# A change to a kernel

A Trainium2 kernel in raw Bass. Each change is traced through the code before it is run; then its result is given, and at the end why.

## The inputs

From the reference program:

~~~python
D_MODEL = 1024
BATCH = 1
SEQ = 512
DEPTH = 2
DEC_BATCH = 8
DEC_SEQ = 1
PAST_LEN = 4096
PAGE_SIZE = 128
N_EVEN = (DEPTH + 1) // 2
N_ODD = DEPTH // 2
POOL_WINDOWS = (2, 4, 8, 16)
POOL_GROUPS = len(POOL_WINDOWS)
POOL_WIDTH = D_MODEL // 2
POOL_GW = POOL_WIDTH // POOL_GROUPS
POOL_BUF = max(POOL_WINDOWS) - 1
MLSTM_HEADS = 4
MLSTM_WIDTH = D_MODEL // 2
MLSTM_HEAD_DIM = MLSTM_WIDTH // MLSTM_HEADS
MLSTM_CHUNK = 128
MIX_WIDTH = POOL_WIDTH + MLSTM_WIDTH
IN_AB = POOL_WIDTH + 4 * MLSTM_WIDTH + 2 * MLSTM_HEADS
S5_GROUP_WIDTH = 16
S5_GROUPS = D_MODEL // S5_GROUP_WIDTH
S5_STATE = 64
S5_CHUNK = 128
S5_DT_MIN = 1e-3
S5_DT_MAX = 1e-1
MOE_GROUPS = 4
MOE_EXPERTS_PER_GROUP = 8
MOE_EXPERTS = MOE_GROUPS * MOE_EXPERTS_PER_GROUP
MOE_TOP_K = 2
MOE_HIDDEN = 256
RMS_EPS = 1e-6
kernel_name = 'hybrid_pool_mlstm_s5_hmoe_step'
~~~

The reference program's inputs, by name, type and shape:

~~~text
x_prompt: float32 [1, 512, 1024]
x_sample: float32 [8, 1, 1024]
state_pool: float32 [1, 8, 15, 512]
state_mlstm_c: float32 [1, 8, 4, 128, 128]
state_mlstm_n: float32 [1, 8, 4, 128]
state_mlstm_m: float32 [1, 8, 4]
state_s5_re: float32 [1, 8, 64, 64]
state_s5_im: float32 [1, 8, 64, 64]
norm_mix: float32 [2, 1024]
norm_ffn: float32 [2, 1024]
norm_final: float32 [1024]
w_in_ab: float32 [1, 1024, 2568]
b_gates: float32 [1, 8]
pool_w: float32 [1, 4, 128, 128]
pool_scale: float32 [1, 512]
w_out_ab: float32 [1, 1024, 1024]
s5_lam_re: float32 [1, 64, 64]
s5_lam_im: float32 [1, 64, 64]
s5_log_step: float32 [1, 64]
s5_b_re: float32 [1, 64, 64, 16]
s5_b_im: float32 [1, 64, 64, 16]
s5_c_re: float32 [1, 64, 16, 64]
s5_c_im: float32 [1, 64, 16, 64]
s5_d: float32 [1, 1024]
w_glu: float32 [1, 1024, 2048]
moe_w_group: float32 [2, 1024, 4]
moe_b_group: float32 [2, 4]
moe_w_expert: float32 [2, 1024, 32]
moe_b_expert: float32 [2, 32]
moe_w_gate: float32 [2, 32, 1024, 256]
moe_w_up: float32 [2, 32, 1024, 256]
moe_w_down: float32 [2, 32, 256, 1024]
~~~

## The kernel

This version passes the check below. Parts that the changes do not touch are left out, as marked.

~~~python
from contextlib import ExitStack
from math import pi
import numpy as np
import concourse.bass as bass
from concourse import mybir
F32 = mybir.dt.float32
I32 = mybir.dt.int32
ALU = mybir.AluOpType
ACT = mybir.ActivationFunctionType
AX = mybir.AxisListType.X
P = 128
D = 1024
KC = D // P
SEQ = 512
NS = 8
NT = SEQ + NS
TILES = SEQ // P
ROWS = [P] * TILES + [NS]
# ... lines 19 to 28 left out
E = 32
CAP = 64
ROUNDS = -(-NT // CAP)
EP = E // 2
# ... lines 33 to 40 left out
for _name, _n in [("ident", P), ("before", P), ("ones", P), ("causal", P), ("window", 4 * NS),
# ... lines 42 to 46 left out
def constants():
# ... lines 48 to 54 left out
    put("ones", np.ones((P, P), np.float32))
# ... lines 56 to 104 left out
ORDER = (0, 1, 2, TILES, TILES - 1)
# ... lines 106 to 109 left out
ROUTED += [("tr", 4), ("pos", 3), ("lg", 4), ("pos", 4), ("total", 0)]
def routed(l, *job):
    return len(ROUTED) * l + ROUTED.index(job) + 1
# ... lines 113 to 141 left out
def bass_hybrid_step(nc, T):
    ctx = ExitStack()
    with ctx:
        sems = {}
        def sem(name):
            if name not in sems:
                sems[name] = ctx.enter_context(nc.semaphore(name))
            return sems[name]
        arena = ctx.enter_context(nc.sbuf_tensor("arena", [P, ARENA], F32))
        idx_list = ctx.enter_context(nc.sbuf_tensor("idx_list", [P, EP], I32))
        idx_dest = ctx.enter_context(nc.sbuf_tensor("idx_dest", [P, EP], I32))
        idx_now = ctx.enter_context(nc.sbuf_tensor("idx_now", [P, 4], I32))
        idx_back = ctx.enter_context(nc.sbuf_tensor("idx_back", [P, 10], I32))
        most = ctx.enter_context(nc.sbuf_tensor("most", [P, 2], I32))
# ... lines 156 to 176 left out
        ident, before, ones, causal = const("ident"), const("before"), const("ones"), const("causal")
        X = place(X_AT, 5, D)
# ... lines 179 to 193 left out
        ohw, ids, ohp = small(5, 2, E), small(5, 2, E), small(5, 2, E)
        first, me, hit = small(E), small(E), small(2, E)
        OH, PRE, both = small(5, E), small(5, E), small(E)
# ... lines 197 to 200 left out
        cntmax = small(1)
# ... lines 202 to 212 left out
        WL = small(EP)
        empty = small(EP)
# ... lines 215 to 265 left out
        OHR = [[place(A + 17536 + P * q, P) for q in range(10)],
# ... lines 267 to 335 left out
        def tile_rows(a, i):
            return a[0:ROWS[i], i, :]
# ... lines 338 to 344 left out
        def first_slots(step, g, l, k):
            t = ORDER[k]
            n = ROWS[t]
# ... lines 348 to 350 left out
            for j in range(2):
                hot = OHR[l][5 * j + t][0:n].rearrange("p (e s) -> p e s", e=2)
# ... lines 353 to 363 left out
        def combined_order(l):
            return range(5) if l else ORDER
# ... lines 366 to 382 left out
        def list_slot(l, b):
            return role(l, ROWS_ROLE)[:, b, 0:E]
        def total_slot(l):
            return role(l, SMALL_ROLE)[:, 0, P:P + E]
# ... lines 387 to 390 left out
        def _(sp):
# ... lines 392 to 479 left out
            def experts(l):
                def turns(r):
                    def pair(p, i):
                        n = 2 * p + E * r
                        for s in range(2):
                            sp.wait_ge(sem(f"gu_done_{l}"), n + s + 1)
                            load_gate_up(l, 2 * (p + SLOTS[l]) + s, i, s)
                        for b in range(2):
                            sp.wait_ge(sem(f"down_done_{l}"), n + b + 1)
                            load_down(l, p + SLOTS[l], i, b)
                    if not isinstance(r, int):
# ... lines 491 to 494 left out
                    if l == 0 or not isinstance(r, int):
# ... lines 496 to 500 left out
                    if l == 0:
                        with sp.Fori(0, EP - 1) as p:
                            pair(p, 0)
                    else:
                        with sp.Fori(0, 4) as k:
                            for i in range(3):
                                pair(3 * k + i, i)
                        pair(12, 0)
# ... lines 509 to 514 left out
                for k, t in enumerate(combined_order(l)):
                    for j in range(2):
                        at = NT * j + P * t
                        load(YG[l][t][j][0:ROWS[t]], yd[l][at:at + ROWS[t]], f"yg_in_{t}")
                    if l and k == 0:
                        load(GB, T["norms"][4], "norm_in")
                sp.wait_ge(sem("most_ready"), l + 1)
                n = sp.value_load(most[0:1, l:l + 1], min_val=0, max_val=NT)
                with sp.If(n > CAP):
                    with sp.Fori(1, ROUNDS) as r:
# ... lines 525 to 542 left out
            sp.wait_ge(sem("v_ready"), EP)
# ... lines 544 to 571 left out
            sp.wait_ge(sem("routed"), routed(1, "main", 4))
            for s in range(2):
                load_gate_up(1, 4 + s, 2, s)
            sp.wait_ge(sem("routed"), routed(1, "lg", 4))
# ... lines 576 to 589 left out
        def _(pe):
# ... lines 591 to 602 left out
            for i in range(5):
                n = ROWS[i]
# ... lines 605 to 686 left out
            numerator(0)
            project(19)
            numerator(1)
            numerator(2)
            for g in range(4):
                pe.wait_ge(sem("pool_mixed"), g + 1)
                ring.wait_free(pe, "pw", g)
                o = slot("pw", g)
                for b in range(2):
                    mm = pe.matmul(o[:, b, 0:HALF], PW[:, g], DT[:, g, b * HALF:(b + 1) * HALF], start=True, stop=True)
                full(mm)
            numerator(3)
            for c in range(TILES):
                ring.wait_emptied(pe, "num", c)
                ring.wait_free(pe, "hT", c)
                o = slot("hT", c)
                transposes(("hT", c), [(o[:, 0, h * P:(h + 1) * P], HM[:, c, h]) for h in range(H)])
            pe.wait_ge(sem("w_out_in"), 16)
            for g in range(4):
                ring.wait_emptied(pe, "pw", g)
            ring.wait_emptied(pe, "hT", TILES - 1)
            def sample_product(o, x, w):
                for k0 in range(0, KC, 4):
                    for b in range(2):
                        for q in range(4):
                            kc = k0 + q
# ... lines 713 to 718 stand in the diff
                    assert ROUTED[emitted[0]] == job
                    emitted[0] += 1
                    mm.then_inc(sem("routed"), 1)
                def first_use(n):
                    ring.wait_emptied(pe, *ROLES[l][n])
                def main(k, *between):
                    if k < 2:
                        first_use(k)
                    else:
                        pe.wait_ge(sem("x_tile"), 10 * l + k - 1)
                    o = main_slot(l, k)
                    i = ORDER[k]
                    if i == TILES:
                        if l == 0:
                            pe.wait_ge(sem("mlstm_parts"), 4)
                        done(sample_product(o, x, w), "main", k)
                        return
                    for q in range(4):
                        b, k0 = q // 2, 4 * (q % 2)
                        if k == 0:
                            w_ready(q)
                        for kc in range(k0, k0 + 4):
                            mm = pe.matmul(o[:, b, :], tokens_of(kc, i), w[:, kc, b * 512:(b + 1) * 512],
                                           start=kc == 0, stop=kc == KC - 1)
                        if q < len(between):
                            for what, kk in between[q]:
                                what(kk)
                    done(mm, "main", k)
                def transpose(k):
                    i = ORDER[k]
                    n = ROWS[i]
# ... lines 750 to 753 left out
                    pe.wait_ge(sem("x_tile"), 10 * l + k + 1)
                    o = role(l, ROWS_ROLE)
                    for kc in range(KC):
                        mm = pe.transpose(o[:, kc // 4, (kc % 4) * P:(kc % 4) * P + n], X[0:n, i, kc * P:(kc + 1) * P],
                                          ident[0:n, 0:n])
                    done(mm, "tr", k)
                def logits(k):
                    n = ROWS[ORDER[k]]
                    if k == 0:
                        first_use(SMALL_ROLE)
                    else:
                        pe.wait_ge(sem("lg_read"), 5 * l + k)
                    pe.wait_ge(sem("tr_copied"), 5 * l + k + 1)
                    o = role(l, SMALL_ROLE)
                    for kc in range(KC):
                        mm = pe.matmul(o[0:n, 0, 0:36], HTB[l][k % 2][:, kc, 0:n], WR[l][:, kc], start=kc == 0,
                                       stop=kc == KC - 1)
                    done(mm, "lg", k)
                def position(k):
                    t = ORDER[k]
                    n = ROWS[t]
                    pe.wait_ge(sem("chosen"), 5 * l + k + 1)
                    if k in (1, 2):
                        pe.wait_ge(sem("ranked"), 5 * l + 1)
                    o = pos_slot(l, k)[0:n]
                    mm = pe.matmul(o, before[0:n, 0:n], OH[0:n, t], start=True, stop=k == 0)
                    if k:
# ... lines 781 to 793 stand in the diff
                main(3)
                main(4, [(transpose, 2)], [(logits, 2), (transpose, 3)], [(logits, 3), (position, 1), (position, 2)])
# ... lines 796 to 827 stand in the diff
                    kc = 4 * b + q
                    mm = pe.transpose(ps[:, b, q * P:(q + 1) * P], XG[l][half][:, kc * P:(kc + 1) * P], ident)
                mm.then_inc(sem(f"xt_done_{l}"), 1)
            def experts(l):
                def turns(r):
                    if not isinstance(r, int):
                        pe.wait_ge(sem(f"lists_{l}"), 3 * r + 1)
                        for b, what in enumerate((ids, ohw)):
                            for q in range(10):
                                mm = pe.matmul(ps[:, b, 0:E], OHR_AGAIN[l][q], what[:, q % 5, q // 5], start=q == 0,
                                               stop=q == 9)
                            mm.then_inc(sem(f"list_done_{l}"), 1)
                    if isinstance(r, int):
                        pe.wait_ge(sem("most_ready"), l + 1)
                    else:
                        pe.wait_ge(sem(f"lists_{l}"), 3 * r + 3)
                    pe.sem_inc(sem("marks"), 1)
                    def tokens(p, half, b):
                        pe.wait_ge(sem(f"xg_in_{l}_{half}"), 8 * (p - half) + 128 * r + 16 * half)
                        transpose_tokens(l, half, b)
                    def hidden(p, s):
                        pe.wait_ge(sem(f"act_ready_{l}"), 2 * p + E * r + s + 3)
                        pe.transpose(ps[:, 4 + s, 0:P], ACTB[l][s], ident).then_inc(sem(f"at_done_{l}"), 1)
                    def loads(i):
                        return -(-(EP - i) // SLOTS[l])
                    def down(p, i, lap):
                        pe.wait_ge(sem(f"at_ready_{l}"), 2 * p + E * r + 2)
                        pe.wait_ge(sem(f"y_ready_{l}"), 2 * p + E * r + 2)
                        for b in range(2):
                            if l == 0:
                                pe.wait_ge(sem(f"wd_in_{l}_{b}"), 16 * lap + 256 * r + 16)
                            elif b == 0:
                                pe.wait_ge(sem(f"wd_in_{l}_{i}"), 32 * lap + 32 * loads(i) * r + 32)
                            for f in range(2):
                                for s in range(2):
                                    mm = pe.matmul(ps[CAP * s:CAP * s + CAP, 6 + b, :], AT[l][s][:, CAP * f:CAP * f + CAP],
                                                   WD[l][i][b][:, 2 * s + f], start=f == 0, stop=f == 1)
                            mm.then_inc(sem(f"down_done_{l}"), 1)
                    def pair(p, half, i, lap, follows=True):
                        for s in range(2):
                            pe.wait_ge(sem(f"wgu_in_{l}_{i}_{s}"), 16 * lap + 16 * loads(i) * r + 16)
                            pe.wait_ge(sem(f"xt_ready_{l}"), 2 * p + E * r + 2)
                            for kc in range(KC):
                                for f in range(2):
                                    mm = pe.matmul(ps[CAP * f:CAP * f + CAP, 2 + s, 0:256],
                                                   XT[l][:, kc, CAP * s:CAP * s + CAP],
# ... lines 874 to 879 stand in the diff
                                mm = pe.transpose(pick_slot(t), PICK[l][:, t], ident)
                            mm.then_inc(sem("picks_by_pe"), 1)
                        for s in range(2):
                            hidden(p, s)
                            if follows:
                                tokens(p + 1, 1 - half, s)
                        down(p, i, lap)
                        if l == 0 and isinstance(r, int):
                            pe.wait_ge(sem("v_ready"), p + 1)
                            pe.wait_ge(sem("m_copied"), p + 1)
                            for j in range(2):
                                for ri in range(2):
                                    mm = pe.transpose(ps[:, 4 + j, P * (1 + ri):P * (2 + ri)],
                                                      (VR, VI)[ri][half][:, j].rearrange("p l c -> p (l c)"),
                                                      ident)
                            mm.then_inc(sem("m_turned"), 1)
                    if not isinstance(r, int):
# ... lines 897 to 903 stand in the diff
                            pe.wait_ge(sem("most_ready"), l + 1)
                            most_rows = pe.value_load(most[0:1, l:l + 1], min_val=0, max_val=NT)
# ... lines 906 to 914 stand in the diff
                        for p in range(12, EP):
                            pair(p, p % 2, p % 3, p // 3, follows=p < EP - 1)
                    if isinstance(r, int):
                        order = combined_order(l)
                        def stored(k):
                            t = order[k]
                            pe.wait_ge(sem(f"yg_in_{t}"), 32 * l + 32)
                            m = ROWS[t]
                            for b in range(2):
                                pe.matmul(last_slot(k)[0:m, b, :], ident[0:m, 0:m],
                                          YG[l][t][1][0:m, 512 * b:512 * b + 512], start=True, stop=False)
                        def picked(k):
                            t = order[k]
                            m = ROWS[t]
                            for b in range(2):
                                mm = pe.matmul(last_slot(k)[0:m, b, :], PICK[l][:, t, 0:m], YL[l][:, b], start=False, stop=True)
                            mm.then_inc(sem("picks_by_pe"), 1)
                        pe.wait_ge(sem("picks_by_act"), 2 * l + 1)
                        stored(0)
                        pe.wait_ge(sem(f"y_ready_{l}"), E + 2)
                        pe.wait_ge(sem("picks_by_act"), 2 * l + 2)
                        picked(0)
                        for k in range(1, 5):
                            if k == 3 and l == 0:
                                pe.wait_ge(sem("m_copied"), 17)
                            if k == 4:
                                pe.wait_ge(sem(f"combined_{l}"), 1)
# ... lines 942 to 951 left out
                with pe.If(n > CAP):
                    drained()
                    with pe.Fori(1, ROUNDS) as r:
# ... lines 955 to 1037 left out
            def glu(i, kcs=range(KC)):
                o = slot("gl", 0, i)
                n = ROWS[i]
# ... lines 1041 to 1104 left out
        def _(act):
            a = nc.scalar
            chain = [0]
            def step(ins):
                chain[0] += 1
                ins.then_inc(sem("act_steps"), 1)
                act.wait_ge(sem("act_steps"), chain[0])
# ... lines 1112 to 1198 left out
            def router(l, gate):
                n = 2 * l + 1
                def squares(k):
# ... lines 1202 to 1204 left out
                    tile_squares(act, n, ORDER[k], HB[l][k % 3], k)
                def turned(k):
                    act.wait_ge(sem("routed"), routed(l, "tr", k))
                    m = ROWS[ORDER[k]]
# ... lines 1209 to 1211 left out
                def normal(k):
                    i = ORDER[k]
# ... lines 1214 to 1217 left out
                    act.dma_start(hd[i * P:i * P + ROWS[i], :], buf[0:ROWS[i]]).then_inc(sem("h_out"), 16)
# ... lines 1219 to 1227 left out
                for k in range(2):
                    gate(k)
                    look_at(k)
                    tile_root(act, n, ORDER[k], k)
# ... lines 1232 to 1234 left out
                tile_root(act, n, ORDER[2], 2)
                look_at(3)
                normal(2)
                tile_root(act, n, ORDER[3], 3)
# ... lines 1239 to 1245 left out
                tile_root(act, n, ORDER[4], 4)
                normal(4)
                act.wait_ge(sem("softmax_args"), l + 1)
# ... lines 1249 to 1253 left out
            def experts(l):
                def turns(r):
                    if isinstance(r, int):
                        step(a.activation(warm, ident[:, 0:1], ACT.Silu))
                    act.sem_inc(sem("marks"), 1)
                    def pair(p, last=False):
                        n = 2 * p + E * r
                        for s in range(2):
                            act.wait_ge(sem(f"gu_done_{l}"), n + s + 1)
                            act.wait_ge(sem(f"act_ready_{l}"), n + 2)
                            a.activation(SIL[l][s], ps[:, 2 + s, 0:P], ACT.Silu).then_inc(sem(f"silu_{l}"), 1)
                        if last:
                            act.wait_ge(sem("picks_by_pe"), 6 * l + 1)
                            step(a.copy(PICK[l][:, 0:4].rearrange("p t n -> p (t n)"), ps[:, 0, :]))
                            a.copy(PICK[l][:, 4], pick_slot(4)).then_inc(sem("picks_by_act"), 1)
                            act.wait_ge(sem(f"y_out_{l}_1"), 112)
                            act.wait_ge(sem(f"down_done_{l}"), E)
                            a.activation(YL[l][:, 1], ps[:, 7, :], ACT.Copy, scale=WL[:, EP - 1:EP]
                                         ).then_inc(sem("picks_by_act"), 1)
                    with act.Fori(0, EP - 1) as p:
                        pair(p)
                    if isinstance(r, int):
                        act.wait_ge(sem("most_ready"), l + 1)
                        most_rows = act.value_load(most[0:1, l:l + 1], min_val=0, max_val=NT)
                    pair(EP - 1, isinstance(r, int))
                    act.sem_inc(sem("marks"), 1)
                    if isinstance(r, int):
# ... lines 1281 to 1283 left out
                if l == 0:
                    act.wait_ge(sem("v_ready"), EP)
                    act.wait_ge(sem("m_turned"), EP + 2)
# ... lines 1287 to 1296 left out
                with act.If(n > CAP):
                    with act.Fori(1, ROUNDS) as r:
# ... lines 1299 to 1308 left out
                    if l == 0:
                        done = [14]
                        def again(ins):
                            done[0] += 1
                            ins.then_inc(sem(f"rounds_done_{l}"), 1)
                            act.wait_ge(sem(f"rounds_done_{l}"), done[0])
# ... lines 1315 to 1368 left out
            def gate(ch, k):
                i = ORDER[k] if ch else k
# ... lines 1371 to 1376 left out
                elif ch:
                    act.wait_ge(sem("routed"), routed(1, "main", k))
# ... lines 1379 to 1382 left out
                a.activation(SIG[q % 2][0:ROWS[i]], src, ACT.Sigmoid).then_inc(sem("sig_ready"), 1)
# ... lines 1384 to 1388 left out
        def _(dve):
            v = nc.vector
            chain = [0]
            def step(ins):
                chain[0] += 1
                ins.then_inc(sem("dve_steps"), 1)
                dve.wait_ge(sem("dve_steps"), chain[0])
# ... lines 1396 to 1406 left out
            def ht_out(i):
                take(dve, "ht", i)
                n = ROWS[i]
# ... lines 1410 to 1529 left out
            step(v.tensor_reduce(sden[:, 4:8], prod, AX, ALU.add))
# ... lines 1531 to 1568 left out
            def choose(l, k):
                t = ORDER[k]
                n = ROWS[t]
                one = slice(t, t + 1)
                dve.wait_ge(sem("routed"), routed(l, "lg", k))
                v.scalar_tensor_tensor(LG[0:n, t], role(l, SMALL_ROLE)[0:n, 0, 0:36], rstd[0:n, one], BR[l][0:n],
                                       ALU.mult, ALU.add).then_inc(sem("lg_read"), 1)
                dve.wait_ge(sem("lg_read"), 5 * l + k + 1)
                gl, el = LG[0:n, t, 0:4], LG[0:n, t, 4:36]
                step(v.tensor_reduce(gmax[0:n, one], gl, AX, ALU.max))
                stt(gfirst[0:n], gl, gmax[0:n, one], const("revg")[0:n], ALU.is_equal, ALU.mult)
                step(v.tensor_reduce(gtop[0:n], gfirst[0:n], AX, ALU.max))
# ... lines 1581 to 1583 left out
                for j, top in enumerate((m1, m2)):
                    step(v.tensor_reduce(top[0:n, one], me[0:n], AX, ALU.max))
                    stt(first[0:n], me[0:n], top[0:n, one], const("reve")[0:n], ALU.is_equal, ALU.mult)
                    step(v.tensor_reduce(ET[0:n, j, one], first[0:n], AX, ALU.max))
# ... lines 1588 to 1590 left out
                v.tensor_tensor(OH[0:n, t], ohp[0:n, t, 0], ohp[0:n, t, 1], ALU.add).then_inc(sem("chosen"), 1)
                dve.wait_ge(sem("chosen"), 5 * l + k + 1)
                if k:
                    tt(both if k == 4 else PRE[:, k + 1], PRE[:, k] if k > 1 else OH[:, ORDER[0]], OH[:, t], ALU.add)
                tokid = const("tokid")[0:n].rearrange("p (j t) -> p t j", j=2)[:, t]
                tt(ids[0:n, t], ohp[0:n, t], spread(tokid, E), ALU.mult)
            def rank(l, k):
                t = ORDER[k]
                n = ROWS[t]
                dve.wait_ge(sem("routed"), routed(l, "pos", max(k, 2) if k else 0))
                tt(hit[0:n], ohp[0:n, t], spread_mid(pos_slot(l, k)[0:n], 2), ALU.mult)
                step(v.tensor_reduce(RK[0:n, :, t], hit[0:n], AX, ALU.add))
                ts(OHR[l][t][0:n], const("iota")[0:n], RK[0:n, 0, t:t + 1], None, ALU.is_equal)
                v.tensor_scalar(OHR[l][5 + t][0:n], const("iota")[0:n], RK[0:n, 1, t:t + 1], None, ALU.is_equal
                                ).then_inc(sem("ranked"), 1)
                dve.wait_ge(sem("ranked"), 5 * l + k + 1)
            def recip(l, k):
                i = ORDER[k]
# ... lines 1609 to 1611 left out
            def variance(l, k):
                tile_variance(dve, 2 * l + 1, ORDER[k], k)
            def mixed(k):
                i = ORDER[k]
                dve.wait_ge(sem("routed"), routed(0, "main", k))
                n = ROWS[i]
# ... lines 1618 to 1632 left out
            def sample_of_mlstm():
                dve.wait_ge(sem("kb_in"), 48)
                tt(KB, KB, CS, ALU.mult)
                step(v.tensor_reduce(rs, KB, AX, ALU.add))
                tt(MIX[:, H:2 * H, SEQ:NT], rs.rearrange("p (n h) -> p h n", h=H), Zo[:, :, SEQ:NT], ALU.mult)
                dve.sem_inc(sem("mlstm_parts"), 1)
            def router(l, produce):
# ... lines 1640 to 1642 left out
                choose(l, 0)
                produce(1)
                if l == 0:
                    sample_of_mlstm()
                variance(l, 1)
                recip(l, 1)
                choose(l, 1)
                rank(l, 0)
                produce(2)
                variance(l, 2)
                produce(3)
                recip(l, 2)
                choose(l, 2)
                variance(l, 3)
                recip(l, 3)
                choose(l, 3)
                produce(4)
                dve.sem_inc(sem("x_mixed"), 1)
                rank(l, 1)
                rank(l, 2)
                variance(l, 4)
                rank(l, 3)
                recip(l, 4)
                choose(l, 4)
                tt(gexp, LG[:, :, 0:4], spread(gmax, 4), ALU.subtract)
                tt(dexp, m2, m1, ALU.subtract)
                dve.sem_inc(sem("softmax_args"), 1)
# ... lines 1670 to 1675 stand in the diff
                ts(dsum, dexp, 1.0, None, ALU.add)
                step(v.reciprocal(dsum, dsum))
                tt(pw_[:, 0], dsum, gw, ALU.mult)
                tt(pw_[:, 1], pw_[:, 0], dexp, ALU.mult)
                for j in range(2):
                    tt(ohw[:, :, j], ohp[:, :, j], spread(pw_[:, j], E), ALU.mult)
                dve.sem_inc(sem("weighted"), 1)
# ... lines 1683 to 1692 stand in the diff
                ts(EID, ET, -float(CAP), float(E * CAP), ALU.mult, ALU.add)
                dve.wait_ge(sem(f"list_done_{l}"), 2)
                of_pairs(WL, list_slot(l, 1), step)
                dve.sem_inc(sem(f"lists_{l}"), 1)
            def tokens_out(l, n, b):
                dve.wait_ge(sem(f"xt_done_{l}"), n + b + 5)
                v.tensor_tensor(XT[l][:, 4 * b:4 * b + 4], ps[:, b, :].rearrange("p (k t) -> p k t", k=4),
                                spread(GK[:, l, 4 * b:4 * b + 4], P), ALU.mult).then_inc(sem(f"xt_ready_{l}"), 1)
            def of_pairs(out, src, step):
                step(v.tensor_copy(out[0:CAP], src[0:CAP, 0:E:2]))
                step(v.tensor_copy(out[CAP:P], src[CAP:P, 1:E:2]))
            def rows_of_lists(l, src, step):
                held, second = hit[:, 0, 0:EP], hit[:, 1, 0:EP]
                of_pairs(held, src, step)
                step(v.tensor_scalar(empty, held, 0.0, 65536.0, ALU.is_equal, ALU.mult))
                step(v.tensor_scalar(second, held, NT + 0.5, -float(NT), ALU.is_gt, ALU.mult))
                step(v.scalar_tensor_tensor(held, held, -1.0, empty, ALU.add, ALU.add))
                step(v.tensor_tensor(idx_list[:, :], held, second, ALU.add))
                return held, second
            def experts(l):
                def lists_again(r):
                    n = 26
                    def lstep(ins, k):
                        ins.then_inc(sem(f"list_steps_{l}"), 1)
                        dve.wait_ge(sem(f"list_steps_{l}"), n * r + k - n)
                    at = [17]
                    def nstep(ins):
# ... lines 1720 to 1742 left out
                def turns(r):
                    if not isinstance(r, int):
                        lists_again(r)
                    def pair(p, k, half, follows, last=False):
                        n = 2 * p + E * r
                        for s in range(2):
                            dve.wait_ge(sem(f"silu_{l}"), n + s + 1)
                            v.tensor_tensor(ACTB[l][s], SIL[l][s], ps[:, 2 + s, P:2 * P], ALU.mult
                                            ).then_inc(sem(f"act_ready_{l}"), 1)
                        for s in range(2):
                            dve.wait_ge(sem(f"at_done_{l}"), n + s + 1)
                            v.tensor_copy(AT[l][s], ps[:, 4 + s, 0:P]).then_inc(sem(f"at_ready_{l}"), 1)
                        if follows:
                            for b in range(2):
                                tokens_out(l, n + 2, b)
                        if last:
                            dve.wait_ge(sem(f"y_out_{l}_1"), 112)
                            dve.wait_ge(sem(f"down_done_{l}"), E - 1)
                            v.tensor_scalar(YL[l][:, 0], ps[:, 6, :], WL[:, EP - 1:EP], None, ALU.mult
                                            ).then_inc(sem(f"y_ready_{l}"), 2)
                        else:
                            if not (isinstance(k, int) and isinstance(r, int) and k + r == 0):
                                gone = 16 * k + 128 * r
                                if half and not isinstance(r, int):
                                    gone = gone - 16
                                dve.wait_ge(sem(f"y_out_{l}_{half}"), gone)
                            w = WL[:, bass.ds(p, 1)].broadcast_to((P, 512))
                            for b in range(2):
                                dve.wait_ge(sem(f"down_done_{l}"), n + b + 1)
                                v.tensor_tensor(YE[l][half][:, 512 * b:512 * b + 512], ps[:, 6 + b, :], w, ALU.mult
                                                ).then_inc(sem(f"y_ready_{l}"), 1)
                        if l == 0 and isinstance(r, int):
                            dve.wait_ge(sem("m_turned"), p + 3)
                            v.tensor_copy(M[:, bass.ds(2 * p, 2)].rearrange("p j r n -> p j (r n)"),
                                          ps[:, 4:6, P:3 * P]).then_inc(sem("m_copied"), 1)
                    if not isinstance(r, int):
                        for s in range(2):
                            tokens_out(l, E * r, s)
                    if isinstance(r, int):
# ... lines 1782 to 1790 left out
                    for half in range(2):
                        pair(half, 0, half, True)
                    with dve.Fori(1, E // 4 - 1) as k:
                        for half in range(2):
                            pair(2 * k + half, k, half, True)
                    if isinstance(r, int):
                        dve.wait_ge(sem("most_ready"), l + 1)
                        most_rows = dve.value_load(most[0:1, l:l + 1], min_val=0, max_val=NT)
                    pair(E // 2 - 2, E // 4 - 1, 0, True)
                    pair(E // 2 - 1, E // 4 - 1, 1, False, isinstance(r, int))
                    if isinstance(r, int):
                        nn_ = 2 * l + 2
                        order = combined_order(l)
                        def add_stored(k):
                            t = order[k]
                            m = ROWS[t]
                            dve.wait_ge(sem(f"yg_in_{t}"), 32 * l + 32)
                            step(v.tensor_tensor(X[0:m, t, :], X[0:m, t, :], YG[l][t][0][0:m], ALU.add))
                        def add_last(k):
                            t = order[k]
                            m = ROWS[t]
# ... lines 1812 to 1845 left out
                with dve.If(n > CAP):
                    with dve.Fori(1, ROUNDS) as r:
# ... lines 1848 to 1944 left out
            def gated(ch, k):
                i = ORDER[k] if ch else k
                q = 5 * ch + k
                n = ROWS[i]
                if ch:
                    dve.wait_ge(sem("routed"), routed(1, "main", k))
# ... lines 1951 to 1983 left out
        def _(pool):
            g_ = nc.gpsimd
            chain = [0]
            def step(ins):
                chain[0] += 1
                ins.then_inc(sem("pool_steps"), 1)
                pool.wait_ge(sem("pool_steps"), chain[0])
# ... lines 1991 to 2069 left out
            def experts(l):
                pool.wait_ge(sem("x_tile"), 10 * l + 5)
                for k in range(4):
                    pool.wait_ge(sem("ranked"), 5 * l + k + 1)
                    first_slots(step, g_, l, k).then_inc(sem("first_held"), 1)
                    pool.wait_ge(sem("first_held"), 5 * l + k + 1)
                pool.wait_ge(sem("kz_out"), 48)
                pool.wait_ge(sem("h_out"), 80 * l + 80)
                def matrices(p, half, t):
                    done = [0]
                    def mul_add(out, a, b, c, d, op, tmp):
                        for o, x, y, f in ((out, a, b, ALU.mult), (tmp, c, d, ALU.mult), (out, out, tmp, op)):
                            done[0] += 1
                            g_.tensor_tensor(o, x, y, f).then_inc(sem("matrix_steps"), 1)
                            pool.wait_ge(sem("matrix_steps"), 12 * t + done[0])
# ... lines 2085 to 2099 left out
                def turns(r):
                    pool.wait_ge(sem(f"lists_{l}"), 3 * r + 2)
                    pool.sem_inc(sem("marks"), 1)
                    def gather(p, half):
                        t = p + 16 * r
                        now = idx_now[:, half:half + 1]
                        pool.wait_ge(sem(f"xt_done_{l}"), 2 * t + 2)
                        pool.sem_inc(sem("marks"), 1)
                        g_.tensor_copy(now, idx_list[:, bass.ds(p, 1)]).then_inc(sem(f"idx_{l}"), 1)
                        pool.wait_ge(sem(f"idx_{l}"), t)
                        pool.sem_inc(sem("marks"), 1)
                        g_.indirect_dma_start(out=XG[l][half], out_offset=None, in_=hd,
                                              in_offset=bass.IndirectOffsetOnAxis(ap=now, axis=0),
                                              bounds_check=NT - 1, oob_is_err=False
                                              ).then_inc(sem(f"xg_in_{l}_{half}"), 16)
                    def scatter(p, half):
                        now = idx_now[:, 2 + half:3 + half]
                        pool.wait_ge(sem(f"y_ready_{l}"), 2 * p + E * r + 4)
                        pool.sem_inc(sem("marks"), 1)
                        g_.tensor_copy(now, idx_dest[:, bass.ds(p, 1)]).then_inc(sem(f"idx_dest_{l}"), 1)
                        pool.wait_ge(sem(f"idx_dest_{l}"), p + EP * r + (1 if isinstance(r, int) else 0))
                        pool.sem_inc(sem("marks"), 1)
                        g_.indirect_dma_start(out=yd[l], out_offset=bass.IndirectOffsetOnAxis(ap=now, axis=0),
                                              in_=YE[l][half], in_offset=None,
                                              bounds_check=2 * NT - 1, oob_is_err=False
                                              ).then_inc(sem(f"y_out_{l}_{half}"), 16)
                    def build(p, half):
                        if l == 0 and isinstance(r, int):
                            matrices(p, half, p)
# ... lines 2129 to 2134 stand in the diff
                        pool.wait_ge(sem("stored"), 16 * 7)
                        pool.wait_ge(sem("s5_in"), 96)
                        step(g_.tensor_scalar(CIN[1], CIN[1], -1.0, None, ALU.mult))
                    build(0, 0)
# ... lines 2139 to 2149 stand in the diff
                        scatter(EP - 1, 1)
                        for s in range(2):
                            pool.wait_ge(sem(f"y_out_{l}_{s}"), 128 * r + 128 - 16 * s)
                        pool.sem_inc(sem("marks"), 1)
                        for j in range(2):
                            if j:
                                pool.wait_ge(sem(f"more_in_{l}"), 160 * r - 80)
                                pool.sem_inc(sem("marks"), 1)
                            for t in range(5):
                                m = ROWS[t]
                                g_.indirect_dma_start(out=X[0:m, t], out_offset=None, in_=yd[l],
                                                      in_offset=bass.IndirectOffsetOnAxis(
                                                          ap=idx_back[0:m, 5 * j + t:5 * j + t + 1], axis=0),
                                                      bounds_check=2 * NT - 1, oob_is_err=False, compute_op=ALU.add
                                                      ).then_inc(sem(f"more_in_{l}"), 16)
                    if isinstance(r, int):
                        return most_rows
                n = turns(0)
                with pool.If(n > CAP):
                    if l == 0:
                        pool.wait_ge(sem("pad_ready"), 1)
                    with pool.Fori(1, ROUNDS) as r:
                        with pool.If(n > r * CAP):
                            turns(r)
                    pool.wait_ge(sem(f"rounds_done_{l}"), 14)
            experts(0)
            pool.wait_ge(sem("xt_done_0"), E + 4)
# ... lines 2177 to 2192 left out
def kernel(**inputs):
# ... lines 2194 to 2209 left out
    down = n["moe_w_down"].reshape(2, EP, 4, P, 2, 512).transpose(0, 4, 1, 3, 2, 5)
# ... lines 2211 to 2256 left out
~~~

## The check

Each version is built for the chip and then run in the instruction-level simulator with its race detector on. The run must end, and the outputs must be finite and agree with the reference within bounds. A version can fail by a data race, a semaphore race, a deadlock, NaN or inf, wrong values, a read of memory that it has not written, or a refusal by the build. The simulator fills memory that was never written with NaN and refuses most reads of bytes that still belong to an earlier tile.

## Change 1, to the kernel above

~~~diff
--- before.py
+++ after.py
@@ -713,6 +713,13 @@
                             mm = pe.matmul(o[32 * q:32 * q + NS, b, :], x[:, kc, SEQ:NT],
                                            w[:, kc, b * 512:(b + 1) * 512], start=k0 == 0, stop=k0 == KC - 4)
                 return mm
+            def list_part(l, b, k):
+                t = ORDER[k]
+                n = ROWS[t]
+                for j in range(2):
+                    mm = pe.matmul(list_slot(l, b), OHR[l][5 * j + t][0:n], (ids, ohw)[b][0:n, t, j],
+                                   start=k + j == 0, stop=k == 4 and j == 1)
+                return mm
             def router(l, x, tokens_of, w, w_ready):
                 emitted = [0]
                 def done(mm, *job):
@@ -781,13 +788,6 @@
                         mm = pe.matmul(o, ones[:, 0:n], PRE[:, k] if k > 1 else OH[:, ORDER[0]], start=False, stop=True)
                     if k != 1:
                         done(mm, "pos", k)
-                def list_part(b, k):
-                    t = ORDER[k]
-                    n = ROWS[t]
-                    for j in range(2):
-                        mm = pe.matmul(list_slot(l, b), OHR[l][5 * j + t][0:n], (ids, ohw)[b][0:n, t, j],
-                                       start=k + j == 0, stop=k == 4 and j == 1)
-                    return mm
                 main(0)
                 main(1, [(transpose, 0)], [(logits, 0)])
                 main(2, [(transpose, 1)], [(logits, 1)], [(position, 0)])
@@ -796,32 +796,34 @@
                 transpose(4)
                 position(3)
                 logits(4)
-                for k in range(4):
-                    pe.wait_ge(sem("ranked"), 5 * l + k + 1)
-                    list_part(0, k)
-                position(4)
                 def first_rows(k, b):
                     t = ORDER[k]
                     n = ROWS[t]
                     return pe.matmul(main_slot(l, 0)[:, b, :], HELD[l][0:n, k], X[0:n, t, 512 * b:512 * b + 512],
                                      start=k == 0, stop=k == 4)
-                pe.wait_ge(sem("first_held"), 5 * l + 4)
                 for k in range(4):
+                    pe.wait_ge(sem("first_held"), 5 * l + k + 1)
                     for b in range(2):
                         first_rows(k, b)
+                position(4)
+                pe.wait_ge(sem("lg_read"), 5 * l + 5)
+                done(pe.matmul(total_slot(l), ones, both, start=True, stop=True), "total", 0)
+                pe.wait_ge(sem("ranked"), 5 * l + 4)
+                for k in range(2):
+                    list_part(l, 0, k)
                 pe.wait_ge(sem("first_held"), 5 * l + 5)
                 for b in range(2):
                     first_rows(4, b).then_inc(sem("first_rows"), 1)
-                mm = list_part(0, 4)
+                for k in range(2, 5):
+                    mm = list_part(l, 0, k)
                 mm.then_inc(sem(f"list_done_{l}"), 1)
-                pe.wait_ge(sem("lg_read"), 5 * l + 5)
-                done(pe.matmul(total_slot(l), ones, both, start=True, stop=True), "total", 0)
                 for b in range(2):
                     pe.wait_ge(sem("first_copied"), 2 * l + b + 1)
                     transpose_tokens(l, 0, b)
+            def weight_lists(l):
                 pe.wait_ge(sem("weighted"), l + 1)
                 for k in range(5):
-                    mm = list_part(1, k)
+                    mm = list_part(l, 1, k)
                 mm.then_inc(sem(f"list_done_{l}"), 1)
             def transpose_tokens(l, half, b):
                 for q in range(4):
@@ -874,6 +876,8 @@
                                                    WGU[l][i][s][:, kc, 256 * f:256 * f + 256],
                                                    start=kc == 0, stop=kc == KC - 1)
                             mm.then_inc(sem(f"gu_done_{l}"), 1)
+                            if isinstance(r, int) and isinstance(p, int) and p + s == 0:
+                                weight_lists(l)
                         if isinstance(r, int) and not follows:
                             pe.wait_ge(sem("picks_made"), l + 1)
                             for t in range(5):
@@ -897,7 +901,9 @@
                         for s in range(2):
                             tokens(0, 0, s)
                     if l == 0:
-                        with pe.Fori(0, EP // 2 - 1) as k:
+                        for half in range(2):
+                            pair(half, half, 0, half)
+                        with pe.Fori(1, EP // 2 - 1) as k:
                             for half in range(2):
                                 pair(2 * k + half, half, 0, 2 * k + half)
                         if isinstance(r, int):
@@ -906,9 +912,10 @@
                         pair(EP - 2, 0, 0, EP - 2)
                         pair(EP - 1, 1, 0, EP - 1, follows=False)
                     else:
-                        with pe.Fori(0, 2) as k:
-                            for q in range(6):
-                                pair(6 * k + q, q % 2, q % 3, 2 * k + q // 3)
+                        for q in range(6):
+                            pair(q, q % 2, q % 3, q // 3)
+                        for q in range(6, 12):
+                            pair(q, q % 2, q % 3, q // 3)
                         if isinstance(r, int):
                             pe.wait_ge(sem("most_ready"), l + 1)
                             most_rows = pe.value_load(most[0:1, l:l + 1], min_val=0, max_val=NT)
@@ -1670,6 +1677,10 @@
                 rank(l, 4)
                 dve.wait_ge(sem("first_held"), 5 * l + 4)
                 first_slots(step, v, l, 4).then_inc(sem("first_held"), 1)
+                dve.wait_ge(sem("routed"), routed(l, "total", 0))
+                step(v.tensor_reduce(cntmax, total_slot(l), AX, ALU.max))
+                step(v.tensor_copy(most[:, l:l + 1], cntmax))
+                dve.sem_inc(sem("most_ready"), 1)
                 dve.wait_ge(sem("softmax_exps"), l + 1)
                 step(v.tensor_reduce(gsum, gexp, AX, ALU.add))
                 step(v.reciprocal(gw, gsum))
@@ -1683,10 +1694,6 @@
                 dve.wait_ge(sem(f"list_done_{l}"), 1)
                 held, second = rows_of_lists(l, list_slot(l, 0), step)
                 dve.sem_inc(sem(f"lists_{l}"), 2)
-                dve.wait_ge(sem("routed"), routed(l, "total", 0))
-                step(v.tensor_reduce(cntmax, total_slot(l), AX, ALU.max))
-                step(v.tensor_copy(most[:, l:l + 1], cntmax))
-                dve.sem_inc(sem("most_ready"), 1)
                 for b in range(2):
                     tokens_out(l, 0, b)
                 step(v.tensor_copy(idx_dest[:, :], held))
@@ -2129,6 +2136,7 @@
                     if not isinstance(r, int):
                         gather(0, 0)
                     gather(1, 1)
+                    gather(2, 0)
                     pool.wait_ge(sem(f"lists_{l}"), 3 * r + 3)
                     pool.sem_inc(sem("marks"), 1)
                     if l == 0 and isinstance(r, int):
@@ -2139,11 +2147,15 @@
                     if isinstance(r, int):
                         pool.wait_ge(sem("most_ready"), l + 1)
                         most_rows = pool.value_load(most[0:1, l:l + 1], min_val=0, max_val=NT)
-                    with pool.Fori(0, EP // 2 - 1) as k:
+                    with pool.Fori(0, EP // 2 - 2) as k:
                         for p, half in ((2 * k + 1, 1), (2 * k + 2, 0)):
-                            gather(p + 1, 1 - half)
+                            gather(p + 2, half)
                             scatter(p - 1, 1 - half)
                             build(p, half)
+                    gather(EP - 1, 1)
+                    for p in (EP - 3, EP - 2):
+                        scatter(p - 1, (p - 1) % 2)
+                        build(p, p % 2)
                     scatter(EP - 2, 0)
                     build(EP - 1, 1)
                     if not isinstance(r, int):
~~~

### Trace

1. Inventory, in diff order.
 - `list_part(l, b, k)` moves out of `router`. It writes `list_slot(l, b)` (PSUM) and reads `OHR`, `ids`, `ohw`.
 - PE router tail: list parts 0 to 3 leave their place before `position(4)`. `first_rows` waits per k. `position(4)` follows, then `total`, then list parts 0 and 1, `first_rows(4)`, list parts 2 to 4, and the transposes.
 - `weight_lists(l)` is split out and is called after the first `gu_done` of pair 0 when r is an int.
 - PE expert loops are peeled: l=0 runs `Fori(1, 7)` after two static pairs; l=1 runs 12 static pairs.
 - DVE: the `cntmax`/`most`/`most_ready` block moves before `softmax_exps`.
 - Pool: `gather(2, 0)` is added, gathers run two pairs ahead, and the loop is `Fori(0, 6)` with a tail.

2. Does the `routed` numbering survive? `ROUTED` ends `("pos", 3), ("lg", 4), ("pos", 4), ("total", 0)`. New emission: position(3), logits(4), position(4), total. The assertion `ROUTED[emitted[0]] == job` holds, because `first_rows` and `list_part` emit no job.

3. Does the earlier `first_held` wait in PE form a cycle? PE waits `5 * l + k + 1` for k up to 3. Pool supplies these after `ranked` 5l+4 at most, and rank(3) needs `pos` 3, which is already issued. DVE then goes on to choose(4), which needs `lg` 4, also issued before. Nothing here waits on position(4), so there is no cycle.

4. The moved `total`: `pe.matmul(total_slot(l), ones, both, start=True, stop=True)`. Its operand `both` is written by DVE in choose(l, 4). Order of those lines:
 - `v.tensor_tensor(OH[0:n, t], ...).then_inc(sem("chosen"), 1)`
 - `dve.wait_ge(sem("chosen"), 5 * l + k + 1)`
 - `tt(both if k == 4 else PRE[:, k + 1], ...)`
 So `both` is written strictly after the increment that brings `chosen` to 5l+5.

5. Which PE waits precede the moved matmul? For l=0: `first_held` 1 to 4 (Pool, tiles of k 0 to 3), then `chosen` 5 inside position(4), then `lg_read` 5. `lg_read` 5 is incremented by the first DVE instruction of choose(4), long before `both`. `chosen` 5 comes just before `both`. `first_held` 4 follows rank(3), before choose(4). None follows the write of `both`.

6. What ordered it before? The old text had `pe.wait_ge(sem("first_held"), 5 * l + 5)` ahead of `total`. That increment comes from DVE's `first_slots(step, v, l, 4)`, after choose(4) and rank(4), hence after `both`. In the new text that wait stands after `total`, behind list parts 0 and 1; the `ranked` wait is also after it and asks only for 5l+4.

7. Could the two matmuls of position(4) hide it? They read `OH[0:n, t]` and `PRE[:, 4]`. `PRE[:, 4]` is written in choose(3), after `chosen` 4 but before `chosen` 5, so position(4) is safe. Its own instructions take PE time but do not order DVE's write of `both` before `total`. After `chosen` 5, PE issues position(4) and then `total`, while DVE issues the addition into `both`. The Trainium skill's overview says engines run in parallel and synchronize only through semaphores, and none links these two. For l=1 the counts are 10, 10 and 9, with the same gap, and the old contents would be layer 0's `both`.

8. Is the DVE write perhaps forced early by its own waits? After it, `tt(ids...)`, the softmax arguments and rank(4) follow. rank(4) waits for `pos` 4 in `routed`, which position(4) raises; this orders PE before rank(4), not `both` before `total`. The write and the read of `both` remain unordered.

9. If PE wins at l=0, `both` may still be unwritten in that area; the printed lines do not show an earlier initial write. That would be another symptom of the same missing order.

10. DVE block move: `dve.wait_ge(sem("routed"), routed(l, "total", 0))` now comes after first_slots(4). PE issues `total` without needing DVE's `first_held` 5, so no hang arises. Readers of `most` keep their `most_ready` waits.

11. PSUM neighbours: `total_slot` is in bank 0 of `SMALL_ROLE`, and rank(4) now may read `pos_slot(l, 4)` while `total` writes. The definition of `pos_slot` is left out, so a bank conflict there is undecided.

12. `list_part` inputs: k 0 and 1 need rank(1), covered by `ranked` 5l+4. k 2 to 4 come after `first_held` 5l+5, which follows `ids` and `OHR` of the last tile. Closed.

13. `weight_lists`: does DVE's `list_done` 2 wait block it? DVE runs `tokens_out(l, 0, b)` first, so `xt_ready` 2 is met, PE runs gate/up for s=0, then the weight lists. `weighted` precedes them on DVE. No cycle.

14. Pool gathers: gather(2, 0) waits `xt_done` 6, which pair 0's transposes supply, since `tokens_out` at n=0 waits for 5 and 6. `idx` counts: gather 1 gives 1, gather 2 gives 2. Loop k=0: gathers 3 and 4, scatters 0 and 1. k=5: gathers 13 and 14, scatters 10 and 11. Tail: gather 15, scatters 12, 13, 14. Each runs once, and round 1's gather(0) is the 16th, matching t=16. gather(p+2) waits for the transposes of p+1 or earlier that precede `down(p)`, with no cycle.

15. Weighing: steps 4 to 8 give unordered accesses to `both`, DVE writing and PE reading, present on every schedule in each layer and met first in layer 0's router. The stale or unwritten value would be its consequence. The forecast is that the race detector reports a data race on `both`.

Verdict before the run: it fails with a data race (chance of passing: 4 in 100).

### Result

The version failed with a data race.

~~~text
RaceCondition: Single-core race (core 0)
READ(arena) without proper synchronization with prior op WRITE(arena) which is DVE instruction #294, but this READ is only synchronized with DVE instructions through #293.
Prior Instruction I-7174 : DVE TensorTensor wait:S[chosen]>=5 out=[dt.float32@arena_set+9892:[[52992, 128], [1, 32]]] in=[dt.float32@arena_set+9860:[[52992, 128], [1, 32]], dt.float32@arena_set+9668:[[52992, 128], [1, 32]]] op=AluOpType.add  update:S[dve_steps]++1
Current Instruction I-1562 :  PE Matmult wait:S[lg_read]>=5 out=[dt.float32@ps_set+1152:[[4096, 128], [1, 32]]] in=[dt.float32@arena_set+9892:[[52992, 128], [1, 32]], dt.float32@arena_set+5376:[[52992, 128], [1, 128]]] start_tensor_calc=True stop_tensor_calc=True tile_size=(128, 128) tile_position=(0, 0)  update:S[routed]++1
~~~

## Trying a fix

Steps 4 to 8 found this fault. DVE TensorTensor I-7174, #294, waits `chosen` >= 5 and writes `both` at arena +9892. PE Matmult I-1562 reads it for `total` after only `lg_read` >= 5, hence synchronized through #293. A repair needs a wait after that write: `ranked` 5l+5, raised by rank(l, 4), precedes first_slots.

~~~diff
--- before.py
+++ after.py
@@ -808,6 +808,6 @@
                 position(4)
                 pe.wait_ge(sem("lg_read"), 5 * l + 5)
+                pe.wait_ge(sem("ranked"), 5 * l + 5)
                 done(pe.matmul(total_slot(l), ones, both, start=True, stop=True), "total", 0)
-                pe.wait_ge(sem("ranked"), 5 * l + 4)
                 for k in range(2):
                     list_part(l, 0, k)
~~~

DVE finishes `both` in choose(l, 4) before rank(l, 4) raises `ranked` to 5l+5, so `total` reads a completed sum, also after the reads of `pos_slot(l, 4)`. The list parts stay covered. rank(l, 4) needs only `pos` 4, which position(4) has already issued, so no cycle arises. The remaining risk is a second fault hidden so far: the later weight lists read `OHR` and write a PSUM slot whose placement is left out. Chance of passing: 77 in 100.

The patched version passed the check.

The run confirms the cure within the check; the patched version was not run on a chip. It gives up the overlap of `total` and list parts 0 and 1 with `rank(l, 4)`. Restoring the `first_held` 5l + 5 wait ahead of `total` would also order it, behind `first_slots`. "After only `lg_read` >= 5" is false: `position(4)` also waits for `chosen` 5, the later of the two increments.

## Why change 1 failed

The rule is from the Trainium skill's architecture overview: engines run in parallel and synchronize only through semaphores. An increment covers what its engine finished before it, not the next instruction. Before the change, `pe.wait_ge(sem("first_held"), 5 * l + 5)` stood ahead of `total` and protected it. A chip could therefore read stale counts too (not run).

The trace in hindsight. Steps 4 to 7 decided it, with the right pair and the lost wait. Step 5 holds a false statement: "`first_held` 4 follows rank(3), before choose(4)". That increment is Pool's, made after `ranked` 5l + 4, and nothing printed orders it before or after DVE's `choose(l, 4)`. Even if late, it would not order `both`, so the finding stands.

Step 11's doubt about a bank conflict rested on the omitted `pos_slot`. In the patched version `rank(l, 4)` has read its slot before `total` starts, so that overlap is gone and its run does not settle the doubt. Step 9's unwritten-memory symptom did not show in a run.

To carry over. When an instruction is moved ahead of a wait, check whether that wait was what ordered the write of an operand. If it was, the moved instruction needs another ordering after that write, such as a wait for an increment that the producer makes after it.
